# A change to a kernel

A Trainium2 kernel in raw Bass. Each change is traced through the code before it is run; then its result is given, and at the end why.

## The inputs

From the reference program:

~~~python
D_MODEL = 1024
BATCH = 1
SEQ = 1024
DEPTH = 1
CHUNK = 64
Q_BLOCK = 128
PLE_DIM = 256
DEEPNORM_ALPHA = (2 * DEPTH) ** 0.25
DEEPNORM_BETA = (8 * DEPTH) ** -0.25
LN_EPS = 1e-5
RMS_EPS = 1e-6
MIX_WIDTH = D_MODEL
HEAD_DIM = 64
POOL_WIDTH = MIX_WIDTH // 4
POOL_GROUPS = 4
POOL_GROUP_DIM = POOL_WIDTH // POOL_GROUPS
POOL_WINDOWS = (2, 4, 8, 16)
SSD_WIDTH = 3 * MIX_WIDTH // 8
SSD_HEADS = SSD_WIDTH // HEAD_DIM
SSD_GROUPS = 2
SSD_STATE = 128
SSD_CONV = 4
SSD_XBC_WIDTH = SSD_WIDTH + 2 * SSD_GROUPS * SSD_STATE
SB_WIDTH = MIX_WIDTH - POOL_WIDTH - SSD_WIDTH
SB_HEADS = SB_WIDTH // HEAD_DIM
COL_POOL = 0
COL_Z = COL_POOL + POOL_WIDTH
COL_XBC = COL_Z + SSD_WIDTH
COL_DT = COL_XBC + SSD_XBC_WIDTH
COL_Q = COL_DT + SSD_HEADS
COL_K = COL_Q + SB_WIDTH
COL_V = COL_K + SB_WIDTH
IN_COLS = COL_V + SB_WIDTH
D_FF = ((8 * D_MODEL // 3 + 255) // 256) * 256
FFN_CONV = 3
kernel_name = 'hybrid_pool_ssd_stickbreak_deepnorm_trunk'
_drawn_inputs = setup_inputs
def setup_inputs(seed: int = 0) -> dict:
    key = jax.random.key(seed)
    ks = jax.random.split(key, 26)
    def nrm(k, shape, scale):
        return jax.random.normal(k, shape, jnp.float32) * scale
    dt0 = jnp.exp(jax.random.uniform(ks[6], (DEPTH, SSD_HEADS), jnp.float32, np.log(1e-3), np.log(1e-1)))
    return {
        'x': nrm(ks[0], (BATCH, SEQ, D_MODEL), 1.0),
        'p': nrm(ks[1], (DEPTH, BATCH, SEQ, PLE_DIM), 1.0),
        'w_in': nrm(ks[2], (DEPTH, D_MODEL, IN_COLS), D_MODEL ** -0.5),
        'pool_w': nrm(ks[3], (DEPTH, POOL_GROUPS, POOL_GROUP_DIM, POOL_GROUP_DIM), POOL_GROUP_DIM ** -0.5),
        'pool_scale': 1.0 + nrm(ks[4], (DEPTH, POOL_WIDTH), 0.1),
        'ssd_conv_w': nrm(ks[5], (DEPTH, SSD_CONV, SSD_XBC_WIDTH), SSD_CONV ** -0.5),
        'ssd_conv_b': nrm(ks[7], (DEPTH, SSD_XBC_WIDTH), 0.01),
        'ssd_dt_bias': dt0 + jnp.log(-jnp.expm1(-dt0)),
        'ssd_a_log': jnp.log(jax.random.uniform(ks[8], (DEPTH, SSD_HEADS), jnp.float32, 1.0, 16.0)),
        'ssd_d': 1.0 + nrm(ks[9], (DEPTH, SSD_HEADS), 0.1),
        'ssd_norm_w': 1.0 + nrm(ks[10], (DEPTH, SSD_WIDTH), 0.05),
        'w_out': nrm(ks[11], (DEPTH, MIX_WIDTH, D_MODEL), MIX_WIDTH ** -0.5 * DEEPNORM_BETA),
        'ln1_g': 1.0 + nrm(ks[12], (DEPTH, D_MODEL), 0.05),
        'ln1_b': nrm(ks[13], (DEPTH, D_MODEL), 0.01),
        'ffn_w_up': nrm(ks[14], (DEPTH, D_MODEL, 2 * D_FF), D_MODEL ** -0.5),
        'ffn_conv_w': nrm(ks[15], (DEPTH, FFN_CONV, 2 * D_FF), FFN_CONV ** -0.5),
        'ffn_conv_b': nrm(ks[16], (DEPTH, 2 * D_FF), 0.01),
        'ffn_w_down': nrm(ks[17], (DEPTH, D_FF, D_MODEL), D_FF ** -0.5 * DEEPNORM_BETA),
        'ln2_g': 1.0 + nrm(ks[18], (DEPTH, D_MODEL), 0.05),
        'ln2_b': nrm(ks[19], (DEPTH, D_MODEL), 0.01),
        'ple_w_gate': nrm(ks[20], (DEPTH, D_MODEL, D_MODEL), D_MODEL ** -0.5),
        'ple_w_proj': nrm(ks[21], (DEPTH, PLE_DIM, D_MODEL), PLE_DIM ** -0.5 * DEEPNORM_BETA),
    }
def setup_inputs(seed=0):
    import zlib
    import numpy as np
    out = dict(_drawn_inputs(seed))
    spreads = {}
    factors = {'pool_scale': 2.836,
     'ssd_conv_b': 8.0,
     'ssd_d': 2.94,
     'ssd_norm_w': 3.986,
     'ln1_b': 5.434,
     'ffn_conv_b': 8.0,
     'ln2_b': 5.693}
    for name, (base, spread) in spreads.items():
        noise = np.random.default_rng([zlib.crc32(name.encode()), seed]).standard_normal(out[name].shape)
        drawn = base * np.exp(spread * noise) if base else spread * noise
        out[name] = __import__('jax').numpy.asarray(drawn.astype(out[name].dtype))
    for name, factor in factors.items():
        out[name] = (out[name] * factor).astype(out[name].dtype)
    return out
~~~

## The kernel

This version passes the check below. Parts that the changes do not touch are left out, as marked.

~~~python
from contextlib import ExitStack
import numpy as np
import concourse.bass as bass
from concourse import mybir
F32 = mybir.dt.float32
F32R = mybir.dt.float32r
I32 = mybir.dt.int32
SIGN = -2 ** 31
ALU = mybir.AluOpType
ACT = mybir.ActivationFunctionType
P = 128
D = 1024
S = 1024
HALF = 512
KT = D // P
MT = S // P
HEAD = 64
POOL_W = 256
SSD_W = 384
SSD_HEADS = 6
STATE = 128
CONV = 4
# ... lines 23 to 31 left out
SCALE = HEAD ** -0.5
PAIRS = 3
BIG = 3.0e38
NEG = -3.0e4
COL_Z = POOL_W
COL_XBC = COL_Z + SSD_W
COL_DT = COL_XBC + SSD_W + 4 * STATE
COL_Q = COL_DT + SSD_HEADS
# ... lines 40 to 46 stand in the diff
           "C": COL_XBC + SSD_W + 2 * STATE, "z": COL_Z, "p": 0}
TURNED = ["v0", "v1", "v2", "dt"]
UNITS = [("in", 0), ("in", 1)] + [("x", i) for i in range(KT)] + [("in", i) for i in range(2, len(IN_TILES))]
OUT_ORDER = [5, 6, 7, 0, 1, 3, 2, 4]
# ... lines 51 to 57 left out
UNIT = {u: n for n, u in enumerate(UNITS)}
RAWS = 2
RINGS = 3
RING_OF = {}
# ... lines 62 to 79 stand in the diff
    return n if n < UNIT[("x", 0)] else n - KT
def projection_plan():
    p = 0
    pro = []
# ... lines 84 to 90 left out
    by_step = []
    for g, window in enumerate(WINDOWS):
        pieces = []
        for i, name in enumerate(window):
# ... lines 95 to 114 stand in the diff
                used += cost[i]
                i += 1
            by_step.append(now)
        assert i == len(pieces)
    return pro, by_step
PROLOGUE, BY_STEP = projection_plan()
PLACE = {}
for _it in PROLOGUE + [x[0] for s in BY_STEP for x in s]:
    PLACE[(_it[1], _it[2]) if _it[0] != "turn" else ("turn%d" % _it[1], _it[2])] = _it[3]
DONE_AT = [[it for it, part, parts in s if part == parts - 1] for s in BY_STEP]
# ... lines 125 to 129 left out
SPLIT_AT = {}
for _r in range(5, len(IN_TILES)):
    SPLIT_AT.setdefault(STARTS[_r - 2] + 1, []).append(_r)
def evacuated_at(*names):
    return 1 + max(s for s, d in enumerate(DONE_AT) for it in d if it[:2] in names)
# ... lines 135 to 148 stand in the diff
def task_place(name):
    pairs = [t % 4 if t < TAIL else 2 + (t - TAIL) % 2 for t in range(len(TASKS))]
    t = TASKS.index(name)
    return pairs[t], pairs[:t].count(pairs[t])
# ... lines 153 to 159 left out
def build(nc, ctx, a, out):
    kb = 1024
    top = [2 * kb]
    def put(name, shape, dt=F32, at=None):
        size = -(-4 * int(np.prod(shape[1:])) // 32) * 32
        if at is None:
            at = top[0]
            top[0] += size
        assert at + size <= 229368, (name, at, size)
        return nc.alloc_sbuf_tensor_at(name, shape, dt, offset=at)
    def sem(name):
        return ctx.enter_context(nc.semaphore(name))
    raw = put("raw", [P, RAWS, D])
# ... lines 173 to 180 stand in the diff
    st = put("ln_stats", [P, MT, 16])
    x0 = top[0]
    xh = put("x_hi", [P, KT, S], F32R)
    xl = put("x_lo", [P, KT, S], F32R)
    mh = put("mix_hi", [P, KT, S], F32R, x0)
# ... lines 186 to 191 left out
    def over(name, shape, first, dt=F32, of=0):
        assert first + (4 * int(np.prod(shape[1:])) + of * kb) / (4 * kb) <= 28, name
        return put(name, shape, dt, slot0 + (4 * first + of) * kb)
    stage = over("x_stage", [P, KT, S], 0)
    ht = over("h_tiles", [P, len(H_TILES), S], 1)
    sets = [13, 7]
    qh = [over("q_hi%d" % i, [P, S], sets[i], F32R) for i in range(2)]
# ... lines 199 to 212 stand in the diff
    hs = over("states", [P, MT, SSD_W], 15)
    cb = over("cb", [P, 2, S], 18)
    wt = [over("decayed%d" % i, [P, 2, S], (20, 25)[i]) for i in range(2)]
    ce = [over("c_scaled%d" % i, [P, 2, S], (22, 13)[i]) for i in range(2)]
# ... lines 217 to 236 left out
    h2h = over("last_h_hi", [P, PER_CHUNK, S], 15, F32R)
    h2l = over("last_h_lo", [P, PER_CHUNK, S], 17, F32R)
    last_w = [[over("last_w%d%d" % (i, j), [P, D], s_, F32R) for j, s_ in enumerate(at)]
              for i, at in enumerate(((10, 23), (19, 20)))]
# ... lines 241 to 253 stand in the diff
    split_done = sem("split_done")
# ... lines 255 to 264 stand in the diff
    dt_v = sem("dt_v")
    dt_a = sem("dt_a")
    tap_done, conv_done, silu_done = sem("tap_done"), sem("conv_done"), sem("silu_done")
# ... lines 268 to 298 left out
    def wait_evacuated(eng, p):
        eng.wait_ge(p_free[p % 2], p // 2 + 1)
    def bank_of(p):
        return ps[:, p if p < 4 else p % 2, :]
    def unit_place(n, lo):
        kind, i = UNITS[n]
# ... lines 305 to 315 left out
    def wait_ring_free(eng, n, it=0):
        if n not in RING_OF or RING_OF[n] < RINGS:
            return
        kind, i = UNITS[BY_RING[RING_OF[n] - RINGS]]
        if kind == "in":
            eng.wait_ge(p_full, PLACE[(IN_TILES[i], 1)] + 1)
# ... lines 322 to 329 left out
    def hi(n, it=0):
# ... lines 331 to 335 left out
        nc.scalar.activation(unit_place(n, False), unit_raw(n), ACT.Copy).then_inc(hi_done, 1)
    def lo(n, it=0, eng=nc.vector):
# ... lines 338 to 346 left out
    def _(eng):
# ... lines 348 to 380 left out
        with eng.Fori(0, CHUNKS - 2) as it:
            for j in range(6):
# ... lines 383 to 385 left out
                src = a["u_up"][i + 4 * it] if kind == "up" else a["u_down"][i + 2 * it]
                eng.dma_start(raw[:, n % RAWS, :], src).then_inc(raw_in[n % RAWS], 16)
# ... lines 388 to 398 left out
    def _(eng):
        mm = nc.tensor.matmul
        def three(dst, w_hi, w_lo, x_hi, x_lo, first, last):
            mm(dst, w_hi, x_hi, start=first, stop=False)
            mm(dst, w_hi, x_lo, start=False, stop=False)
            return mm(dst, w_lo, x_hi, start=False, stop=last)
        def piece(it, part, parts):
            kind, name, h, p = it
            bank = bank_of(p)
            if part == 0 and p >= 4:
                wait_evacuated(eng, p - 2 if p >= 6 else p - 4)
            if kind == "tile":
# ... lines 411 to 415 left out
                for kt in range(part * KT // parts, (part + 1) * KT // parts):
                    c = slice(kt * P, (kt + 1) * P)
                    s_ = slice(h * HALF, (h + 1) * HALF)
                    if name == "dt":
                        mm(bank, wh[:, slot, c], xh[:, kt, s_], start=kt == 0, stop=False)
                        last = mm(bank, wh[:, slot, c], xl[:, kt, s_], start=False, stop=kt == KT - 1)
                    else:
                        last = three(bank, wh[:, slot, c], wl[:, slot, c], xh[:, kt, s_], xl[:, kt, s_],
                                     kt == 0, kt == KT - 1)
# ... lines 425 to 432 stand in the diff
                mm(bank[:, 0:DTN], table("tri_le"), sm[:, 5, :], start=True, stop=True)
                last = mm(bank[:, 64:64 + DTN], table("ones"), sm[:, 5, :], start=True, stop=True)
# ... lines 435 to 481 stand in the diff
            for kind, name, h, p in PROLOGUE[:4]:
                s_ = slice(h * HALF, (h + 1) * HALF)
                i = IN_TILES.index(name)
                last = three(bank_of(p), wh[:, i, c], wl[:, i, c], xh[:, kt, s_], xl[:, kt, s_],
                             kt == 0, kt == KT - 1)
                if kt == KT - 1:
                    last.then_inc(p_full, 1)
# ... lines 489 to 505 stand in the diff
            if before and name[:2] == "sp":
                eng.wait_ge(var_done, 1)
            elif before:
                eng.wait_ge(d_free[pair], before)
            return two(pair)
        def turn(dst, src):
            return nc.tensor.transpose(dst, src, table("ident"))
        def evacuated(name):
            pair, before = task_place(name)
            eng.wait_ge(d_free[pair], before + 1)
        def out_rows(m, kts):
# ... lines 517 to 521 left out
            for kt in kts:
# ... lines 523 to 525 left out
                elif kt < 5:
                    eng.wait_ge(ssd_split, (3, 2, 4).index(kt) + 1)
# ... lines 528 to 532 left out
        for name in TASKS:
# ... lines 534 to 558 left out
            dst = bank_pair(name)
# ... lines 560 to 628 left out
        def column_tile(item, slot, n, it=0, halves=(0, 1)):
# ... lines 630 to 672 left out
        def up(t, n, it=0):
# ... lines 674 to 690 left out
        def down(n, d, it=0):
            eng.wait_ge(split_done, n + 2 + 6 * it)
            eng.wait_ge(h_done, d // 8 + 2 + 2 * it)
            for k in range(16):
# ... lines 695 to 697 left out
                s_, c = slice(h * HALF, (h + 1) * HALF), slice(j * P, (j + 1) * P)
# ... lines 699 to 703 left out
        def last_down(n, d):
            def part(k, i):
                s_, c = slice(k // 8 * HALF, (k // 8 + 1) * HALF), slice(k % 8 * P, (k % 8 + 1) * P)
# ... lines 707 to 718 left out
            for k in range(16):
# ... lines 720 to 728 left out
                part(k, 3).then_inc(dn_full, 1)
# ... lines 730 to 732 left out
        def chunk(c, n, it=0):
# ... lines 734 to 747 left out
    def _(eng):
        act = nc.scalar.activation
        def evacuate(it):
            kind, name, h, p = it
            if kind == "sums" or (kind == "turn" and name == 3):
                return
            eng.wait_ge(p_full, p + 1)
# ... lines 755 to 782 stand in the diff
        hi(UNIT[("in", 3)])
# ... lines 784 to 808 stand in the diff
            if n in CONV_AT:
                j = CONV_AT.index(n)
                for hh_ in range(2):
                    wait_evacuated(eng, PLACE[(H_TILES[j], hh_)])
                if j:
                    eng.wait_ge(conv_done, j)
                act(cv[:, j, :], ht[:, j, :], ACT.Identity, scale=param("conv_w", 4 * j + 3),
                    bias=param("conv_b", j)).then_inc(tap_done, 1)
            if n == DT_AT + 1:
                eng.wait_ge(dt_v, 1)
                act(sm[:, 2, :], sm[:, 1, :], ACT.Exp).then_inc(dt_a, 1)
                eng.wait_ge(dt_a, 1)
                act(sm[:, 2, :], sm[:, 2, :], ACT.Ln, bias=1.0)
                act(sm[:, 4, :], param("a_log", 0, DTN), ACT.Exp).then_inc(dt_a, 1)
            if n == SUMS_AT:
# ... lines 824 to 835 stand in the diff
        meet(eng, 1)
        def task(name):
            eng.wait_ge(d_full, TASKS.index(name) + 1)
            pair = task_place(name)[0]
# ... lines 840 to 842 left out
        for g in range(2):
            src, free = task("bt%d" % g)
            act(bn[:, g, :, :].rearrange("p m n -> p (m n)"), src, ACT.Copy).then_inc(free, 1)
# ... lines 846 to 849 left out
        for g in range(2):
            src, free = task("cb%d" % g)
            act(cb[:, g, :], src, ACT.Copy).then_inc(free, 1)
        def exponents(h):
            eng.wait_ge(arg_done, h + 1)
            if h >= 4:
                eng.wait_ge(d_full, TASKS.index("yy0") + 1)
            elif h >= 2:
                eng.wait_ge(sb_split, 3)
                eng.wait_ge(d_full, TASKS.index("st3") + 1)
            act(wt[h // 2 % 2][:, h % 2, :], tmp[:, :], ACT.Exp).then_inc(wexp_done, 1)
            src, free = task("cu%d" % h)
            act(ce[h // 2 % 2][:, h % 2, :], src, ACT.Exp).then_inc(free, 1)
# ... lines 863 to 878 left out
        eng.wait_ge(d_full, TASKS.index("yy1") + 1)
        hi(UNIT[("out", 5)])
        hi(UNIT[("out", 6)])
        for k in range(2):
            src, free = task("po%d" % k)
            act(mh[:, k, :], src, ACT.Copy, scale=param("pool_scale", k)).then_inc(mixh, 1)
# ... lines 885 to 892 left out
        for k, unit in enumerate(OUT_ORDER[5:]):
# ... lines 894 to 896 left out
            act(mh[:, 2 + i, :], cv[:, i, :], ACT.Copy).then_inc(mixh, 1)
        def gain_bias(m):
            eng.wait_ge(t_full, m + 1)
            for kt in range(KT):
                last = act(acc[:, kt, m * P:(m + 1) * P], two(2 + m % 2)[:, kt * P:(kt + 1) * P], ACT.Identity,
                           scale=param("ln1_g", kt), bias=param("ln1_b", kt))
# ... lines 903 to 925 left out
        def tap(c, t, it=0):
# ... lines 927 to 935 left out
        def gate(c, i, it=0):
# ... lines 937 to 948 left out
        def chunk(c, n, it=0):
# ... lines 950 to 977 left out
        for h in range(2):
            eng.wait_ge(*((half_full, 1) if h == 0 else (u_full, LAST_UP + 1)))
            s_ = slice(h * HALF, (h + 1) * HALF)
            act(cf[:, 1, s_], two(LAST_UP % 2)[:, s_], ACT.Identity, scale=param("ff_w", 3 * (4 * c + 3) + 2),
                bias=param("ff_b", 4 * c + 3)).then_inc(half_tap, 1)
        for m in range(MT):
# ... lines 984 to 988 left out
            act(on[:, m % 4, :], two(m % 2), ACT.Identity, scale=st[:, m, 13:14],
                bias=st[:, m, 12:13]).then_inc(o_nrm, 1)
    @block.vector
    def _(eng):
        v = nc.vector
        chained = [0]
        def link(ins):
            chained[0] += 1
            ins.then_inc(dve_chain, 1)
            eng.wait_ge(dve_chain, chained[0])
        def evacuate(it):
            kind, name, h, p = it
            if kind == "sums":
                eng.wait_ge(p_full, p + 1)
                v.tensor_copy(sm[:, 6:8, :], ps[:, p % 2, 0:128].rearrange("p (k n) -> p k n", k=2)[:, :, 0:DTN]
                              ).then_inc(p_free[p % 2], 1)
                wait_evacuated(eng, p)
                v.tensor_tensor(sm[:, 8, :], sm[:, 7, :], sm[:, 6, :], ALU.subtract).then_inc(decay_done, 1)
            elif kind == "turn" and name == 3:
                eng.wait_ge(p_full, p + 1)
                f = slice(4 * h * SSD_HEADS, 4 * (h + 1) * SSD_HEADS)
                by_tile = lambda ap: ap.rearrange("p (m n) -> p m n", m=4)
                src = by_tile(ps[:, p % 2, :])
                link(v.tensor_tensor(by_tile(sm[:, 0, f]), src[:, :, 0:SSD_HEADS],
# ... lines 1013 to 1021 stand in the diff
        def split_dt(n):
            eng.wait_ge(hi_done, n + 1)
            second = lambda ap: ap.rearrange("p (k c) -> p k c", k=KT)[:, :, HEAD:HEAD + SSD_HEADS]
# ... lines 1025 to 1030 stand in the diff
        for it in PROLOGUE[:4]:
            evacuate(it)
        lo(UNIT[("in", 3)])
# ... lines 1034 to 1067 stand in the diff
                    split_dt(UNIT[("in", r)])
                else:
                    lo(UNIT[("in", r)])
            for j, at in enumerate(TAPS_AT):
                if n in at:
# ... lines 1073 to 1075 left out
                    ins = v.scalar_tensor_tensor(out=cv[:, j, b:], in0=ht[:, j, :S - b],
# ... lines 1077 to 1080 left out
                    else:
                        ins.then_inc(conv_done, 1)
            if n == DT_AT:
                wait_evacuated(eng, PLACE[("turn3", 1)])
                v.tensor_scalar(sm[:, 1, :].bitcast(I32), sm[:, 0, :].bitcast(I32), SIGN, None,
                                ALU.bitwise_or).then_inc(dt_v, 1)
            if n == DT_AT + 2:
# ... lines 1088 to 1090 left out
                v.scalar_tensor_tensor(out=sm[:, 5, :], in0=sm[:, 3, :], scalar=-1.0, in1=sm[:, 4, :],
                                       op0=ALU.mult, op1=ALU.mult).then_inc(dt_v, 1)
        meet(eng, 1)
        def task(name):
            eng.wait_ge(d_full, TASKS.index(name) + 1)
            pair = task_place(name)[0]
            return two(pair), d_free[pair]
        def evacuated(name):
            pair, before = task_place(name)
            eng.wait_ge(d_free[pair], before + 1)
        eng.wait_ge(dt_a, 4)
        for k in range(4):
            src, free = task("xt%d" % k)
            for c in range(2):
                ch = 2 * k + c
                ins = v.tensor_tensor(heads(xdt[:, ch, :]), heads(src[:, c * HALF:c * HALF + SSD_W]),
                                      per_head(3, ch), ALU.mult)
                (ins.then_inc(free, 1) if c else ins.then_inc(xdt_done, 1))
        def argument(h):
            src, _ = task("cu%d" % h)
            if h:
                eng.wait_ge(wexp_done, h)
            for c in range(MT):
                t = slice(c * P, (c + 1) * P)
                ins = v.scalar_tensor_tensor(out=tmp[:, t], in0=src[:, t],
                                             scalar=sm[:, 6, c * SSD_HEADS + h:c * SSD_HEADS + h + 1],
                                             in1=table("cap_le"), op0=ALU.subtract, op1=ALU.min)
            ins.then_inc(arg_done, 1)
        def decayed(h):
# ... lines 1120 to 1124 left out
            v.tensor_tensor(c_, c_, cv[:, 5 + g, :], ALU.mult).then_inc(wt_done, 1)
        def gated(i):
            src, free = task("yy%d" % i)
            eng.wait_ge(silu_done, 10)
            v.scalar_tensor_tensor(out=cv[:, i, :], in0=cv[:, i, :], scalar=param("ssd_d", i), in1=src,
                                   op0=ALU.mult, op1=ALU.add).then_inc(free, 1)
            evacuated("yy%d" % i)
            v.tensor_tensor(cv[:, i, :], cv[:, i, :], ht[:, 7 + i, :], ALU.mult).then_inc(hg_done, 1)
        for g in range(PAIRS):
            v.tensor_copy(mh[:, 5 + g, :], sb[:, g, :]).then_inc(mixh, 1)
        for k in range(4):
            src, free = task("st%d" % k)
            for c in range(2 if k < 3 else 1):
# ... lines 1138 to 1141 left out
                ins = v.tensor_tensor(hs[:, ch + 1, :], hs[:, ch + 1, :], src[:, c * HALF:c * HALF + SSD_W], ALU.add)
# ... lines 1143 to 1180 left out
        src, free = task("rm0")
# ... lines 1182 to 1244 left out
        def conv(c, t, it=0):
# ... lines 1246 to 1254 left out
        def product(c, i, it=0):
# ... lines 1256 to 1266 left out
        def add_down(c, it=0, by_half=False, ks=range(16)):
# ... lines 1268 to 1286 left out
        def chunk(c, n, it=0):
# ... lines 1288 to 1336 left out
        for m in range(MT):
# ... lines 1338 to 1345 left out
            v.scalar_tensor_tensor(out=st[:, m, 12:13], in0=st[:, m, 12:13], scalar=-1.0, in1=st[:, m, 13:14],
                                   op0=ALU.mult, op1=ALU.mult).then_inc(o_aff, 1)
# ... lines 1348 to 1350 left out
        v.tensor_tensor(on[:, m % 4, :], on[:, m % 4, :], lnb[:, :], ALU.add).then_inc(o_last, 1)
    @block.gpsimd
    def _(eng):
        g = nc.gpsimd
        chained = [0]
        def link(ins):
            chained[0] += 1
            ins.then_inc(pool_chain, 1)
            eng.wait_ge(pool_chain, chained[0])
        def doubled(dst, src, k, rows, done=None):
            link(g.tensor_copy(dst[rows, :k], src[rows, :k]))
            ins = g.tensor_tensor(dst[rows, k:], src[rows, k:], src[rows, :S - k], ALU.add)
            if done is None:
                link(ins)
            else:
                ins.then_inc(done, 1)
# ... lines 1367 to 1370 left out
        for ch in range(MT):
            if ch % 2:
                pair, before = task_place("xt%d" % (ch // 2))
                eng.wait_ge(d_free[pair], before + 1)
            else:
                eng.wait_ge(xdt_done, ch // 2 + 1)
            g.tensor_tensor(heads(xw[:, ch, :]), heads(xdt[:, ch, :]), per_head(8, ch),
                            ALU.mult).then_inc(xw_done, 1)
        every, upper = slice(0, P), slice(HEAD, P)
        def mean_and_rest(i):
            eng.wait_ge(pool_scaled, i + 1)
            link(g.tensor_tensor(pb[:, 0:16], pb[:, 0:16], table("pool_cnt")[:, 16 * i:16 * i + 16], ALU.mult))
            g.tensor_tensor(ht[:, 10 + i, :], pb[:, :], ht[:, 10 + i, :], ALU.subtract).then_inc(pooled, 1)
# ... lines 1384 to 1387 left out
        for k in range(PAIRS):
            eng.wait_ge(mixh, k + 1)
            g.tensor_tensor(ml[:, 5 + k, :], sb[:, k, :], mh[:, 5 + k, :].bitcast(F32),
                            ALU.subtract).then_inc(sb_split, 1)
# ... lines 1392 to 1400 left out
        for m in range(MT - 1):
            if m in GAIN_ON_VECTOR:
                eng.wait_ge(o_gain, GAIN_ON_VECTOR.index(m) + 1)
# ... lines 1404 to 1406 left out
            g.tensor_tensor(on[:, m % 4, :], on[:, m % 4, :], lnb[:, :], ALU.add).then_inc(o_bias, 1)
# ... lines 1408 to 1410 left out
def _tables():
    i, j = np.arange(P)[:, None], np.arange(P)[None, :]
    one = lambda c: np.broadcast_to(c, (P, P)).astype(np.float32)
    cnt = np.ones((P, P), np.float32)
    for tile in range(2):
# ... lines 1416 to 1424 stand in the diff
def _columns(v):
    return v.reshape(-1, P).T
def kernel(**inputs):
# ... lines 1428 to 1471 left out
~~~

## The check

Each version is built for the chip and then run in the instruction-level simulator with its race detector on. The run must end, and the outputs must be finite and agree with the reference within bounds. A version can fail by a data race, a semaphore race, a deadlock, NaN or inf, wrong values, a read of memory that it has not written, or a refusal by the build. The simulator fills memory that was never written with NaN and refuses most reads of bytes that still belong to an earlier tile.

## Change 1, to the kernel above

~~~diff
--- before.py
+++ after.py
@@ -40,7 +40,7 @@
 COL_K = COL_Q + 384
 COL_V = COL_K + 384
 H_TILES = ["x0", "x1", "x2", "B0", "B1", "C0", "C1", "z0", "z1", "z2", "p0", "p1"]
-WINDOWS = [["v1", "q1", "k1", "x0", "x1", "x2"], ["v2", "q2", "k2", "B0", "B1", "C0"],
+WINDOWS = [["x0", "v1", "q1", "k1", "x1", "x2"], ["B0", "v2", "q2", "k2", "B1", "C0"],
            ["dt", "C1", "z0", "z1", "z2", "p0", "p1"]]
 IN_TILES = ["v0", "q0", "k0"] + [t for w in WINDOWS for t in w]
 IN_COLS = {"q": COL_Q, "k": COL_K, "v": COL_V, "x": COL_XBC, "B": COL_XBC + SSD_W,
@@ -62,18 +62,21 @@
 for _n, _u in enumerate(UNITS):
     if _u[0] in ("in", "gate", "up", "down") and _n < len(UNITS) - 2:
         RING_OF[_n] = len(RING_OF)
-TABLES = ["ident", "ones", "tri_le", "mask_lt", "cap_lt", "cap_le", "neg_ge", "neg_lt",
+TABLES = ["ident", "ones", "tri_le", "cap_le", "cap_gt",
           "pool_cnt", "rms_0", "rms_1", "rms_2", "from_first", "from_last"]
-STEPS = [(g, qh, kb, hd) for g in range(PAIRS) for qh in range(2)
-         for kb in range(4 * qh + 3, -1, -1) for hd in range(2)]
-NSTEP = len(STEPS)
-PER_PAIR = NSTEP // PAIRS
-def first_col(n):
-    _, qh, kb, _ = STEPS[n]
-    return max(0, P * kb - HALF * qh)
-def on_diagonal(n):
-    _, qh, kb, _ = STEPS[n]
-    return kb >= 4 * qh
+Z_TICKS = (0, 3, 6, 14, 17, 20, 23, 25)
+BLOCK_TICK = {3: 6, 2: 17, 1: 23, 0: 27}
+PER_PAIR = 30
+NTICK = PAIRS * PER_PAIR
+Z_AT = {PER_PAIR * g + t: MT * g + i for g in range(PAIRS) for i, t in enumerate(Z_TICKS)}
+AV_TASKS = [(g, k, kb) for g in range(PAIRS) for k in (3, 2, 1, 0) for kb in range(2 * k + 1, -1, -1)]
+TASK_AT = {PER_PAIR * g + BLOCK_TICK[k] + 2 * k + 1 - kb: i for i, (g, k, kb) in enumerate(AV_TASKS)}
+TASKS_A_PAIR = len(AV_TASKS) // PAIRS
+LAG = 2
+def z_block(n):
+    return n // MT, MT - 1 - n % MT
+def weight_column(b):
+    return {7: 0, 6: 2048, 5: 3840, 4: 0, 3: 1280, 2: 2304, 1: 3072, 0: 3584}[b]
 def ple_item(kind, j):
     return (2 * j if j > 1 else j) + (0 if kind == "gate" else 1 if j > 1 else 2)
 def raw_place(n):
@@ -95,20 +98,22 @@
             for h in range(2):
                 it = ("tile", name, h, p)
                 p += 1
-                pieces += [(it, 0, 2), (it, 1, 2)]
+                pieces += [(it, part, 4) for part in range(4)]
             if name == "z2":
                 pieces.append((("sums", "sums", 0, p), 0, 1))
                 p += 1
-            if (name[0] == "q" and i == 1) or (name == "C1" and g == 2):
+            if (name[0] == "q" and i == 2) or (name == "C1" and g == 2):
                 for hh in range(2):
                     pieces.append((("turn", g + 1, hh, p), 0, 1))
                     p += 1
-        cost = [1 if it[0] == "sums" else 2 if it[0] == "turn" else 8 if it[1] == "dt" else 12
+        cost = [1 if it[0] == "sums" else 2 if it[0] == "turn" else 4 if it[1] == "dt" else 6
                 for it, _, _ in pieces]
+        share = [8 if PER_PAIR * g + s in TASK_AT or s in (3, 4, 5, 14) else 5 for s in range(PER_PAIR)]
         used, i = 0, 0
         for s in range(PER_PAIR):
             now = []
-            while i < len(pieces) and (used + cost[i] / 2 <= (s + 1) * sum(cost) / PER_PAIR or s == PER_PAIR - 1):
+            while i < len(pieces) and (used + cost[i] / 2 <= sum(share[:s + 1]) * sum(cost) / sum(share)
+                                       or s == PER_PAIR - 1):
                 if any(part == parts - 1 and it[3] == pieces[i][0][3] - 2 for it, part, parts in now):
                     break
                 now.append(pieces[i])
@@ -135,14 +140,14 @@
 CONV_AT, TAPS_AT = [], []
 for _name in H_TILES[:7]:
     CONV_AT.append(max([evacuated_at(("tile", _name)) + 1] + [t[-1] + 1 for t in TAPS_AT[-1:]]))
-    TAPS_AT.append([s for s in range(CONV_AT[-1] + 1, NSTEP) if s not in SPLIT_AT][:CONV - 1])
+    TAPS_AT.append([s for s in range(CONV_AT[-1] + 1, NTICK) if s not in SPLIT_AT][:CONV - 1])
 DT_AT = evacuated_at(("turn", 3)) + 1
 SUMS_AT = 2 + next(s for s, d in enumerate(DONE_AT) if any(it[0] == "sums" for it in d))
 GAIN_ON_VECTOR = (3, 5, 6, 7)
 LAST_UP = 2 * KT + 4 * CHUNKS - 1
 BY_RING = {r: n for n, r in RING_OF.items()}
-QK_ORDER = [(it[1], it[2]) for it in PROLOGUE + [i for d in DONE_AT for i in d]
-            if it[0] == "tile" and it[1][0] in "qk"]
+HI_ORDER = [(it[0], it[1], it[2]) for it in PROLOGUE + [i for d in DONE_AT for i in d]
+            if (it[0] == "tile" and it[1][0] in "qk") or (it[0] == "turn" and it[1] < PAIRS)]
 TASKS = ["xt0", "xt1", "bt0", "bt1", "xt2", "xt3", "st0", "st1", "st2", "st3", "cb0", "cb1", "cu0", "cu1",
          "cu2", "cu3", "yy0", "cu4", "cu5", "yy1", "po0", "po1", "yy2", "rm0", "sp0", "sp2"]
 TAIL = TASKS.index("rm0")
@@ -173,8 +178,8 @@
     wh = put("w_hi", [P, RINGS, D], F32R)
     wl = put("w_lo", [P, RINGS, D], F32R)
     tab = put("tables", [P, len(TABLES), P])
-    neg_ge = put("neg_ge_r", [P, P], F32R)
-    neg_lt = put("neg_lt_r", [P, P], F32R)
+    ul = put("weights_t_lo", [P, HALF], F32R)
+    zero = put("zero", [P, 1])
     pool_w = put("pool_w", [P, 2, P])
     par = put("params", [P, N_PARAMS])
     sm = put("small", [P, 10, DTN])
@@ -199,14 +204,12 @@
     ql = [over("q_lo%d" % i, [P, S], sets[i] + 1, F32R) for i in range(2)]
     kh = [over("k_hi%d" % i, [P, S], sets[i] + 2, F32R) for i in range(2)]
     kl = [over("k_lo%d" % i, [P, S], sets[i] + 3, F32R) for i in range(2)]
-    vn = [over("v_nat%d" % i, [P, MT, P], sets[i] + 4) for i in range(2)]
-    vt = over("v_t", [P, S], 12)
-    zs = over("z_scaled", [P, 3, HALF], 18)
-    sph = over("sp_hi", [P, 3, HALF], 18, F32R, 6)
-    spl = over("sp_lo", [P, 3, HALF], 18, F32R, 12)
-    na = over("abs_z", [P, 2, HALF], 18, F32, 18)
-    u = over("weights", [P, 2, HALF], 18, F32, 22)
-    sp = over("softplus", [P, HALF], 18, F32, 26)
+    vh = [over("v_hi%d" % i, [P, MT, P], sets[i] + 4, F32R) for i in range(2)]
+    vl = [over("v_lo%d" % i, [P, MT, P], sets[i] + 5, F32R) for i in range(2)]
+    vt = [over("v_t%d" % i, [P, S], sets[i] + 5) for i in range(2)]
+    dtt = over("dt_t", [P, S], sets[1] + 3)
+    wts = over("weights", [P, 5376], 19)
+    uh = over("weights_t_hi", [P, HALF], 19, F32R, 21)
     sb = over("sb_out", [P, PAIRS, S], 25)
     cv = over("conv", [P, 7, S], 0)
     bn = over("b_natural", [P, 2, MT, P], 13)
@@ -241,13 +244,17 @@
     ps = ctx.enter_context(nc.psum_tensor("ps", [P, 8, HALF], F32))
     def two(i):
         return ps[:, 2 * i:2 * i + 2, :].rearrange("p b n -> p (b n)")
+    def scores(hd):
+        return two(1 + hd)
+    def weights(hd, b):
+        c = weight_column(b) + hd * (b + 1) * P
+        return wts[:, c:c + (b + 1) * P]
     def table(name):
         return tab[:, TABLES.index(name), :]
     def param(name, i=0, n=1):
         c = PARAMS[name] + i
         return par[:, c:c + n]
     const_in = sem("const_in")
-    const_r = sem("const_r")
     x_raw = [sem("x_raw%d" % i) for i in range(KT)]
     raw_in = [sem("raw_in%d" % i) for i in range(RAWS)]
     hi_done = sem("hi_done")
@@ -255,10 +262,9 @@
     barrier = sem("barrier")
     p_full = sem("p_full")
     p_free = [sem("p_free%d" % i) for i in range(2)]
-    qk_hi = sem("qk_hi")
-    z_full, zs_done = sem("z_full"), sem("zs_done")
-    e_done, l_done, lo_done = sem("e_done"), sem("l_done"), sem("lo_done")
-    tri_full, u_done, w_done, av_done = sem("tri_full"), sem("u_done"), sem("w_done"), sem("av_done")
+    qkv_hi = sem("qkv_hi")
+    z_full, z_masked, beta_done, w_done = sem("z_full"), sem("z_masked"), sem("beta_done"), sem("w_done")
+    wt_full, wt_hi, wt_lo, av_done = sem("wt_full"), sem("wt_hi"), sem("wt_lo"), sem("av_done")
     o_out = sem("o_out")
     dve_chain = sem("dve_chain")
     pool_chain = sem("pool_chain")
@@ -425,8 +431,9 @@
             elif kind == "turn":
                 for hh_ in range(2):
                     wait_evacuated(eng, PLACE[(TURNED[name], hh_)])
+                src = dtt if TURNED[name] == "dt" else vt[name % 2]
                 for j in range(4):
-                    last = nc.tensor.transpose(bank[:, j * P:(j + 1) * P], vt[:, (4 * h + j) * P:(4 * h + j + 1) * P],
+                    last = nc.tensor.transpose(bank[:, j * P:(j + 1) * P], src[:, (4 * h + j) * P:(4 * h + j + 1) * P],
                                                table("ident"))
             else:
                 eng.wait_ge(dt_v, 2)
@@ -435,47 +442,48 @@
             if part == parts - 1:
                 last.then_inc(p_full, 1)
         def z_scores(n):
-            g, q_half, key, hd = STEPS[n]
-            if n % PER_PAIR == 0:
+            g, b = z_block(n)
+            if b == MT - 1:
                 for name in ("q%d" % g, "k%d" % g):
                     for h in range(2):
                         wait_evacuated(eng, PLACE[(name, h)])
-            if n >= 2:
-                eng.wait_ge(zs_done, n - 1)
-            r = slice(HEAD * hd, HEAD * hd + HEAD)
-            kc = slice(key * P, (key + 1) * P)
-            c0 = first_col(n)
-            qc = slice(q_half * HALF + c0, (q_half + 1) * HALF)
-            s_ = g % 2
-            three(ps[:, 2 + n % 2, c0:], kh[s_][r, kc], kl[s_][r, kc], qh[s_][r, qc], ql[s_][r, qc],
-                  True, True).then_inc(z_full, 1)
-        def suffix(n):
-            hd, c0 = STEPS[n][3], first_col(n)
-            first = STEPS[n][2] == 4 * STEPS[n][1] + 3
-            eng.wait_ge(lo_done, n + 1)
-            dst = ps[:, 4 + hd, c0:]
-            mm(dst, neg_ge[:, :], sph[:, n % 3, c0:], start=first, stop=False, skip_group_check=True)
-            mm(dst, neg_ge[:, :], spl[:, n % 3, c0:], start=False, stop=True,
-               skip_group_check=True).then_inc(tri_full, 1)
-        def rest_and_values(n):
-            g, q_half, key, hd = STEPS[n]
-            c0 = first_col(n)
-            eng.wait_ge(u_done, n + 1)
-            if key:
-                dst = ps[:, 4 + hd, c0:]
-                mm(dst, neg_lt[:, :], sph[:, n % 3, c0:], start=False, stop=False, skip_group_check=True)
-                mm(dst, neg_lt[:, :], spl[:, n % 3, c0:], start=False, stop=True, skip_group_check=True)
-            first = key == 4 * q_half + 3
-            o = 2 * g + q_half
-            if first and o >= 2:
-                eng.wait_ge(o_out, o - 1)
-            if first and q_half == 0:
+            if n:
+                eng.wait_ge(w_done, 2 * n)
+            s_, qc = g % 2, slice(b * P, (b + 1) * P)
+            for c0 in range(0, (b + 1) * P, HALF):
+                kc = slice(c0, min(c0 + HALF, (b + 1) * P))
+                for i, (q_, k_) in enumerate(((qh, kh), (qh, kl), (ql, kh))):
+                    for hd in range(2):
+                        r = slice(HEAD * hd, HEAD * hd + HEAD)
+                        last = mm(ps[:, 2 + 2 * hd + c0 // HALF, 0:kc.stop - c0], q_[s_][r, qc], k_[s_][r, kc],
+                                  start=i == 0, stop=i == 2)
+            last.then_inc(z_full, 1)
+        def turn_weights(i):
+            g, k, kb = AV_TASKS[i]
+            eng.wait_ge(w_done, 2 * (MT * g + MT - 2 * k))
+            if i:
+                eng.wait_ge(wt_lo, i)
+            for hd in range(2):
+                for j in range(2):
+                    if 2 * k + j >= kb:
+                        last = nc.tensor.transpose(ps[:, 6, (2 * hd + j) * P:(2 * hd + j + 1) * P],
+                                                   weights(hd, 2 * k + j)[:, kb * P:(kb + 1) * P], table("ident"))
+            last.then_inc(wt_full, 1)
+        def values(i):
+            g, k, kb = AV_TASKS[i]
+            eng.wait_ge(wt_lo, i + 1)
+            first = kb == 2 * k + 1
+            if first and i:
+                eng.wait_ge(o_out, 4 * g + 3 - k)
+            if first and k == 3:
                 for h in range(2):
                     wait_evacuated(eng, PLACE[("turn%d" % g, h)])
-            eng.wait_ge(w_done, n + 1)
-            r = slice(HEAD * hd, HEAD * hd + HEAD)
-            mm(ps[r, 6 + o % 2, c0:], vn[g % 2][:, key, r], u[:, n % 2, c0:], start=first, stop=True,
-               skip_group_check=True).then_inc(av_done, 1)
+            for hd in range(2):
+                c = slice(2 * hd * P + (P if first else 0), (2 * hd + 2) * P)
+                for j, (v_, u_) in enumerate(((vh, uh), (vh, ul), (vl, uh))):
+                    last = mm(ps[:, 7, c], v_[g % 2][:, kb, :], u_[:, c], start=first and hd == 0 and j == 0, stop=True,
+                              skip_group_check=True)
+            last.then_inc(av_done, 1)
         for kt in range(KT):
             eng.wait_ge(split_done, UNIT[("x", kt)] + 1)
             c = slice(kt * P, (kt + 1) * P)
@@ -489,17 +497,16 @@
         for it in PROLOGUE[4:]:
             if it[0] == "turn":
                 eng.wait_ge(const_in, 48)
-                eng.wait_ge(const_r, 1)
             piece(it, 0, 1)
-        for n in range(-2, NSTEP):
-            if n >= 0:
-                suffix(n)
-            if n + 2 < NSTEP:
-                z_scores(n + 2)
-            for pc in (BY_STEP[0] if n == -1 else BY_STEP[n] if n > 0 else []):
+        for t in range(NTICK + LAG):
+            if t in Z_AT:
+                z_scores(Z_AT[t])
+            if t - 1 in TASK_AT:
+                values(TASK_AT[t - 1])
+            if t in TASK_AT:
+                turn_weights(TASK_AT[t])
+            for pc in (BY_STEP[t] if t < NTICK else []):
                 piece(*pc)
-            if n >= 0:
-                rest_and_values(n)
         meet(eng, 1)
         def bank_pair(name):
             pair, before = task_place(name)
@@ -755,28 +762,28 @@
             bank = bank_of(p)
             s_ = slice(h * HALF, (h + 1) * HALF)
             if kind == "turn":
-                act(vn[name % 2][:, 4 * h:4 * h + 4, :].rearrange("p m n -> p (m n)"), bank,
-                    ACT.Copy).then_inc(p_free[p % 2], 1)
+                act(vh[name % 2][:, 4 * h:4 * h + 4, :].rearrange("p m n -> p (m n)"), bank,
+                    ACT.Copy).then_inc(qkv_hi, 1)
             elif name in H_TILES:
-                if name == "p1":
+                if name == "z2":
                     for hh_ in range(2):
                         wait_evacuated(eng, PLACE[("turn3", hh_)])
+                if name in ("p0", "p1"):
+                    eng.wait_ge(av_done, 2 * TASKS_A_PAIR)
                 act(ht[:, H_TILES.index(name), s_], bank, ACT.Copy).then_inc(p_free[p % 2], 1)
             elif name in TURNED:
                 g = TURNED.index(name)
-                if g:
-                    for hh_ in range(2):
-                        wait_evacuated(eng, PLACE[("turn%d" % (g - 1), hh_)])
-                act(vt[:, s_], bank, ACT.Copy).then_inc(p_free[p % 2], 1)
+                if name == "v2":
+                    eng.wait_ge(av_done, TASKS_A_PAIR)
+                dst = dtt if name == "dt" else vt[g % 2]
+                act(dst[:, s_], bank, ACT.Copy).then_inc(p_free[p % 2], 1)
             else:
                 g = int(name[1])
-                act((qh if name[0] == "q" else kh)[g % 2][:, s_], bank, ACT.Copy).then_inc(qk_hi, 1)
+                act((qh if name[0] == "q" else kh)[g % 2][:, s_], bank, ACT.Copy).then_inc(qkv_hi, 1)
         for n in range(UNIT[("in", 2)]):
             hi(n)
         eng.wait_ge(const_in, 48)
-        act(neg_ge[:, :], table("neg_ge"), ACT.Copy)
-        act(neg_lt[:, :], table("neg_lt"), ACT.Copy).then_inc(const_r, 1)
-        nc.scalar.preload_act_table_set("natural_log_exp_and_others")
+        nc.scalar.preload_act_table(ACT.Sigmoid)
         hi(UNIT[("in", 2)])
         for it in PROLOGUE[:4]:
             evacuate(it)
@@ -784,25 +791,35 @@
         hi(UNIT[("in", 4)])
         for it in PROLOGUE[4:]:
             evacuate(it)
-        for n in range(-2, NSTEP + 1):
-            if 0 <= n + 1 < NSTEP:
-                k, c0 = n + 1, first_col(n + 1)
-                eng.wait_ge(zs_done, k + 1)
-                act(na[:, k % 2, c0:], na[:, k % 2, c0:], ACT.Exp, scale=-1.0).then_inc(e_done, 1)
-                eng.wait_ge(e_done, k + 1)
-                act(na[:, k % 2, c0:], na[:, k % 2, c0:], ACT.Ln, bias=1.0).then_inc(l_done, 1)
-            if 0 <= n < NSTEP:
-                c0 = first_col(n)
-                eng.wait_ge(u_done, n + 1)
-                act(u[:, n % 2, c0:], u[:, n % 2, c0:], ACT.Exp).then_inc(w_done, 1)
-            if 0 <= n + 2 < NSTEP:
-                k, c0 = n + 2, first_col(n + 2)
-                eng.wait_ge(z_full, k + 1)
-                if k >= 3:
-                    eng.wait_ge(u_done, k - 2)
-                act(zs[:, k % 3, c0:], ps[:, 2 + k % 2, c0:], ACT.Copy, scale=SCALE)
-                act(na[:, k % 2, c0:], ps[:, 2 + k % 2, c0:], ACT.Abs, scale=SCALE).then_inc(zs_done, 1)
-            for it in (DONE_AT[n - 1] if 1 <= n <= NSTEP else []):
+        def sticks(n, hd):
+            _, b = z_block(n)
+            keys = (b + 1) * P
+            z = scores(hd)[:, 0:keys]
+            if hd == 0:
+                eng.wait_ge(z_masked, n + 1)
+            act(weights(hd, b), z, ACT.Sigmoid, scale=SCALE)
+            act(z, z, ACT.Sigmoid, scale=-SCALE).then_inc(beta_done, 1)
+        def outputs(g, k):
+            eng.wait_ge(av_done, TASKS_A_PAIR * g + sum(2 * j + 2 for j in range(k, 4)))
+            q = slice(2 * k * P, (2 * k + 2) * P)
+            act(sb[0:HEAD, g, q], ps[0:HEAD, 7, 0:2 * P], ACT.Copy)
+            act(sb[HEAD:P, g, q], ps[HEAD:P, 7, 2 * P:4 * P], ACT.Copy).then_inc(o_out, 1)
+        for n in range(NTICK + LAG):
+            if n in TASK_AT:
+                i = TASK_AT[n]
+                c0 = 0 if AV_TASKS[i][2] < 2 * AV_TASKS[i][1] + 1 else P
+                pair = lambda ap: ap.rearrange("p (h n) -> p h n", h=2)[:, :, c0:]
+                eng.wait_ge(wt_full, i + 1)
+                act(pair(uh[:, :]), pair(ps[:, 6, :]), ACT.Copy).then_inc(wt_hi, 1)
+            if n in Z_AT:
+                sticks(Z_AT[n], 0)
+                if z_block(Z_AT[n])[1] < 4:
+                    sticks(Z_AT[n], 1)
+            elif n - 1 in Z_AT and z_block(Z_AT[n - 1])[1] >= 4:
+                sticks(Z_AT[n - 1], 1)
+            if n - 2 in TASK_AT and AV_TASKS[TASK_AT[n - 2]][2] == 0:
+                outputs(*AV_TASKS[TASK_AT[n - 2]][:2])
+            for it in (DONE_AT[n - 1] if 1 <= n <= NTICK else []):
                 evacuate(it)
             for r in SPLIT_AT.get(n, []):
                 hi(UNIT[("in", r)])
@@ -824,12 +841,7 @@
                 eng.wait_ge(decay_done, 1)
                 act(sm[:, 8, :], sm[:, 8, :], ACT.Exp).then_inc(dt_a, 1)
                 act(sm[:, 9, :], sm[:, 7, :], ACT.Exp).then_inc(dt_a, 1)
-            if n >= 1 and STEPS[n - 1][2] == 0 and STEPS[n - 1][3] == 1:
-                g, q_half = STEPS[n - 1][:2]
-                eng.wait_ge(av_done, n)
-                act(sb[:, g, q_half * HALF:(q_half + 1) * HALF], ps[:, 6 + q_half, :],
-                    ACT.Copy).then_inc(o_out, 1)
-            if n == NSTEP - 1:
+            if n == NTICK + LAG - 1:
                 eng.wait_ge(conv_done, 7)
                 for j in range(3):
                     act(cv[:, j, :], cv[:, j, :], ACT.Silu).then_inc(silu_done, 1)
@@ -1013,9 +1025,15 @@
                                      by_tile(param("dt_bias", 4 * h * SSD_HEADS, 4 * SSD_HEADS)), ALU.add))
                 v.tensor_tensor(by_tile(sm[:, 0, f]), by_tile(sm[:, 0, f]), src[:, :, HEAD:HEAD + SSD_HEADS],
                                 ALU.add).then_inc(p_free[p % 2], 1)
+            elif kind == "turn":
+                eng.wait_ge(qkv_hi, HI_ORDER.index((kind, name, h)) + 1)
+                blocks = slice(4 * h, 4 * h + 4)
+                v.tensor_tensor(vl[name % 2][:, blocks, :].rearrange("p m n -> p (m n)"), bank_of(p),
+                                vh[name % 2][:, blocks, :].rearrange("p m n -> p (m n)").bitcast(F32),
+                                ALU.subtract).then_inc(p_free[p % 2], 1)
             elif kind == "tile" and name[0] in "qk":
                 g, s_ = int(name[1]), slice(h * HALF, (h + 1) * HALF)
-                eng.wait_ge(qk_hi, QK_ORDER.index((name, h)) + 1)
+                eng.wait_ge(qkv_hi, HI_ORDER.index((kind, name, h)) + 1)
                 hi_, lo_ = (qh, ql) if name[0] == "q" else (kh, kl)
                 v.tensor_tensor(lo_[g % 2][:, s_], bank_of(p), hi_[g % 2][:, s_].bitcast(F32),
                                 ALU.subtract).then_inc(p_free[p % 2], 1)
@@ -1025,6 +1043,7 @@
             h_, l_ = unit_place(n, False), unit_place(n, True)
             link(v.tensor_tensor(l_, unit_raw(n), h_.bitcast(F32), ALU.subtract))
             v.tensor_copy(second(h_), second(l_).bitcast(F32)).then_inc(split_done, 1)
+        link(v.memset(zero[:, :], 0.0))
         for n in range(UNIT[("in", 2)] + 1):
             lo(n)
         eng.wait_ge(const_in, 48)
@@ -1034,34 +1053,37 @@
         lo(UNIT[("in", 4)])
         for it in PROLOGUE[4:]:
             evacuate(it)
-        for n in range(-2, NSTEP + 1):
-            if 0 <= n < NSTEP:
-                c0, hd = first_col(n), STEPS[n][3]
-                eng.wait_ge(tri_full, n + 1)
-                if n >= 2:
-                    eng.wait_ge(av_done, n - 1)
-                ins = v.tensor_tensor(u[:, n % 2, c0:], zs[:, n % 3, c0:], ps[:, 4 + hd, c0:], ALU.add)
-                if on_diagonal(n):
-                    link(ins)
-                    d = u[:, n % 2, c0:c0 + P]
-                    ins = v.tensor_tensor(d, d, table("cap_lt"), ALU.min)
-                ins.then_inc(u_done, 1)
-            if 0 <= n + 1 < NSTEP:
-                k, c0 = n + 1, first_col(n + 1)
-                eng.wait_ge(l_done, k + 1)
-                if k:
-                    eng.wait_ge(lo_done, k)
-                link(v.scalar_tensor_tensor(out=sp[:, c0:], in0=zs[:, k % 3, c0:], scalar=0.0,
-                                            in1=na[:, k % 2, c0:], op0=ALU.max, op1=ALU.add))
-                if on_diagonal(k):
-                    d = sp[:, c0:c0 + P]
-                    link(v.tensor_tensor(d, d, table("mask_lt"), ALU.mult))
-                if k >= 3:
-                    eng.wait_ge(av_done, k - 2)
-                link(v.tensor_copy(sph[:, k % 3, c0:], sp[:, c0:]))
-                v.tensor_tensor(spl[:, k % 3, c0:], sp[:, c0:], sph[:, k % 3, c0:].bitcast(F32),
-                                ALU.subtract).then_inc(lo_done, 1)
-            for it in (DONE_AT[n - 1] if 1 <= n <= NSTEP else []):
+        def remains(n, hd):
+            _, b = z_block(n)
+            keys = (b + 1) * P
+            z = scores(hd)[:, 0:keys]
+            eng.wait_ge(beta_done, 2 * n + hd + 1)
+            link(v.tensor_tensor_scan(z[:, ::-1], z[:, ::-1], zero[:, 0:1].broadcast_to([P, keys]), 1.0,
+                                      ALU.mult, ALU.add))
+            w = weights(hd, b)[:, 0:keys - 1]
+            v.tensor_tensor(w, w, z[:, 1:keys], ALU.mult).then_inc(w_done, 1)
+        for n in range(NTICK + LAG):
+            if n in Z_AT:
+                b = z_block(Z_AT[n])[1]
+                eng.wait_ge(z_full, Z_AT[n] + 1)
+                c0 = b % 4 * P
+                z = ps[:, 2 + b // 4:5 + b // 4:2, c0:c0 + P]
+                v.tensor_tensor(z, z, table("cap_gt").unsqueeze(1).broadcast_to([P, 2, P]),
+                                ALU.min).then_inc(z_masked, 1)
+            if n in TASK_AT:
+                i = TASK_AT[n]
+                c0 = 0 if AV_TASKS[i][2] < 2 * AV_TASKS[i][1] + 1 else P
+                pair = lambda ap: ap.rearrange("p (h n) -> p h n", h=2)[:, :, c0:]
+                eng.wait_ge(wt_hi, i + 1)
+                v.tensor_tensor(pair(ul[:, :]), pair(ps[:, 6, :]), pair(uh[:, :]).bitcast(F32),
+                                ALU.subtract).then_inc(wt_lo, 1)
+            if n - 1 in Z_AT:
+                remains(Z_AT[n - 1], 0)
+                if z_block(Z_AT[n - 1])[1] < 4:
+                    remains(Z_AT[n - 1], 1)
+            elif n - 2 in Z_AT and z_block(Z_AT[n - 2])[1] >= 4:
+                remains(Z_AT[n - 2], 1)
+            for it in (DONE_AT[n - 1] if 1 <= n <= NTICK else []):
                 evacuate(it)
             for r in SPLIT_AT.get(n, []):
                 if IN_TILES[r] == "dt":
@@ -1416,9 +1438,8 @@
         for half in range(2):
             w = (2, 4, 8, 16)[2 * tile + half]
             cnt[HEAD * half:HEAD * half + HEAD, 16 * tile:16 * tile + 16] = w / np.minimum(np.arange(16) + 1, w)
-    t = {"ident": one(i == j), "ones": one(i >= 0), "tri_le": one(i <= j), "mask_lt": one(i < j),
-         "cap_lt": np.where(i < j, BIG, NEG), "cap_le": np.where(i <= j, BIG, NEG),
-         "neg_ge": -one(i >= j), "neg_lt": -one(i < j),
+    t = {"ident": one(i == j), "ones": one(i >= 0), "tri_le": one(i <= j),
+         "cap_le": np.where(i <= j, BIG, NEG), "cap_gt": np.where(i > j, BIG, NEG / SCALE),
          "rms_0": one(j < HEAD), "rms_1": one((i < HEAD) == (j < HEAD)), "rms_2": one(j >= HEAD),
          "from_first": one(i == 0), "from_last": one(i == P - 1), "pool_cnt": cnt}
     return np.concatenate([t[k].astype(np.float32) for k in TABLES], axis=1)
~~~

### Trace

1. The diff in order.
 - `WINDOWS` is reordered. The tables lose the four mask/neg entries and gain `cap_gt`.
 - `STEPS` gives way to `Z_TICKS`, `BLOCK_TICK`, `AV_TASKS` and `TASK_AT`.
 - The planner cuts tiles in four parts. `HI_ORDER` replaces `QK_ORDER`.
 - SBUF: `ul`, `zero`, `vh`/`vl`, two `vt`, `dtt`, `wts` and `uh` are new. `zs`, `sph`, `spl`, `na`, `u` and `sp` go.
 - PSUM: scores in banks 2-5, turned weights in bank 6, outputs in bank 7.
 - Semaphores: `qkv_hi`, `z_masked`, `beta_done`, `wt_full`, `wt_hi`, `wt_lo`; `o_out` gets new counts.
 - TensorE: `z_scores`, `turn_weights`, `values`, and a tick loop.
 - ScalarE: `sticks`, `outputs`, and a tick loop.
 - VectorE: `remains`, mask, low parts, and a tick loop.

2. Space. Is `wts` clear of `sb`? From slot 19, 5376·4 = 21504 bytes = 21 KiB. `uh` sits 21 KiB in and takes 2 KiB, ending 23 KiB past slot 19, below slot 25 (24 KiB on). In the fixed area, two [P, P] tensors and three tables go (2560 bytes), while `ul` and `zero` add 2080. Closed.

3. Weight columns. Blocks 7, 6, 5 take 0-2048, 2048-3840 and 3840-5376; blocks 4 to 0 reuse 0-3840. Can block 4 overwrite block 7 early? The k=3 tasks are at ticks 6 to 13. Block 4 is scored at tick 14, and `sticks` waits on `z_masked`, which waits on `z_full`. That increment is on a matmul issued after the tick-13 transposes. The Trainium skill's TensorE page says matmuls complete in program order, and a transpose is a matmul. Closed.

4. Arithmetic. Queries are on partitions and keys on columns. `cap_gt` holds BIG where i > j and NEG/SCALE elsewhere, so masked keys give sigmoid(-30000) = 0 and a complement of 1. The reversed scan with initial 1.0 yields suffix products, and `z[:, 1:keys]` multiplies each weight by the product of later keys. The last key of a tile is masked for every query, so leaving its weight unmultiplied costs nothing. The scan and the product each have one PSUM tensor input.

5. PSUM accumulation in bank 7. `start=first and hd == 0 and j == 0` fires once per k. The skill's PSUM page says this clears bits over the whole bank on the written quadrants, here all four. The columns of hd 1 and the half first reached at kb = 2k then overwrite, and later matmuls add. The page's warning about a second clear inside a group does not bite, since there is only one start. Closed.

6. Bank 6 and `uh`/`ul`. `turn_weights(i)` waits `wt_lo` ≥ i, so VectorE's read is over; that read waited on `wt_hi`, so ScalarE's is over too. `values(i-1)` precedes `turn_weights(i)` on TensorE, so `wt_full` covers the old reads of `uh` and `ul`. No race here.

7. Score handshakes for the first trips. `z_scores(1)` at tick 3 waits `w_done` ≥ 2; `remains(0, 0)` and `remains(0, 1)` are in VectorE ticks 1 and 2. At tick 6, `turn_weights(0)` needs `w_done` ≥ 2·(8-6) = 4, and block 6 finishes in VectorE ticks 4 and 5. At tick 17 the threshold is 8, and block 4 finishes at ticks 15 and 16. These advance.

8. Output handshake. `values` for a first key block has `if first and i: eng.wait_ge(o_out, 4 * g + 3 - k)`. ScalarE increments `o_out` in `outputs`, called where `n - 2 in TASK_AT and AV_TASKS[TASK_AT[n - 2]][2] == 0`, after the `uh` copy of the same tick. Can the copy hold back the output that TensorE needs?
 - k=3 to k=2: the last task is at tick 13, so `outputs(0, 3)` is in ScalarE tick 15. Tick 15 is not in `TASK_AT`, so no copy stands before it; `av_done` ≥ 8 is met by `values` in TensorE tick 14. The first `values` of k=2 is in tick 18 and needs `o_out` ≥ 1. Passes.
 - k=2 to k=1: k=2 tasks run from 17 (kb=5) to 22 (kb=0). k=1 tasks run 23 (kb=3), 24 (kb=2), 25, 26. `outputs(0, 2)` is therefore in ScalarE tick 24, which does have a task.

9. Tick 24 by hand. Indices: k=3 has tasks 0-7, k=2 has 8-13, tick 23 is task 14, tick 24 is task 15.
 - TensorE, tick 24: `values(14)` is first, through `if t - 1 in TASK_AT`. It is (0, 1, 3), and kb = 3 = 2k+1, so `first` holds. It waits `o_out` ≥ 0+3-1 = 2. Only afterwards does `turn_weights(15)` raise `wt_full` to 16.
 - ScalarE, tick 24: 24 is in `TASK_AT`, so `eng.wait_ge(wt_full, 16)` comes first. `outputs(0, 2)`, which raises `o_out` from 1 to 2, stands below it in the same iteration.
 
 TensorE needs `o_out` = 2 before issuing the transposes; ScalarE needs those transposes before issuing the instruction that makes `o_out` = 2. Each queue is in order. `av_done` ≥ 14 for that output was already met, since `values(13)` ran in TensorE tick 23, but ScalarE never reaches it.

10. Does anything else break the circle? The printed increments of `o_out` are only the one in `outputs`, and its earlier calls supply one (tick 15). VectorE touches neither `o_out` nor `wt_full`; in tick 24 it waits `wt_hi` ≥ 16 and stops as well. The same shape recurs at tick 28: `values` of task (0, 0, 1) needs `o_out` ≥ 3, while ScalarE tick 28 first waits on the transposes of the tick-28 task.

11. Remaining places, briefly. `vl[i]` shares bytes with `vt[i]`; half h of `vl` is written only after the transposes of that half, and `v2` waits `av_done` ≥ 20 before refilling the first buffer. `dtt` lies on `kl[1]`, last read in pair 1, and dt tiles come in window 2 at ticks of 60 and up. `p0`/`p1` wait `av_done` ≥ 40. No fault found there. The circle in step 9 does not use the lines left out of the planner.

12. Weighing. Numerics, space and bank use trace clean. The crossed waits at tick 24 follow from program order alone and hold on every schedule, in the first head pair, before any output is formed. The forecast is a run that stops with TensorE on `o_out` and ScalarE on `wt_full`.

Verdict before the run: it deadlocks (chance of passing: 4 in 100).

### Result

The version deadlocked.

~~~text
DeadlockException: Deadlock detected!
simulate(): machine quiescent with 42 timeline(s) still parked — deadlock:
  core 0 I-1055: parked on SemWait { wait: SyncWait { sync_type: semaphore, id: 126, ant_name: Some("o_out"), wait_mode: sem_ge_imm, wait_value: Some(2), wait_reg: None }, receive_overhead_ns: 29 }
  core 0 I-170: parked on SemWait { wait: SyncWait { sync_type: semaphore, id: 112, ant_name: Some("split_done"), wait_mode: sem_ge_imm, wait_value: Some(19), wait_reg: None }, receive_overhead_ns: 0 }
  core 0 I-5463: parked on SemWait { wait: SyncWait { sync_type: semaphore, id: 122, ant_name: Some("wt_full"), wait_mode: sem_ge_imm, wait_value: Some(16), wait_reg: None }, receive_overhead_ns: 8 }
[cut]
~~~

## Trying a fix

Step 9 found this: I-1055 is TensorE in `values(14)` on `o_out` ≥ 2, and I-5463 is ScalarE on `wt_full` ≥ 16. Calling `outputs` before the `uh` copy also frees tick 28, step 10's `o_out` ≥ 3; delaying TensorE's start would reshape the schedule.

~~~diff
--- before.py
+++ after.py
@@ -806,4 +806,6 @@
             act(sb[HEAD:P, g, q], ps[HEAD:P, 7, 2 * P:4 * P], ACT.Copy).then_inc(o_out, 1)
         for n in range(NTICK + LAG):
+            if n - 2 in TASK_AT and AV_TASKS[TASK_AT[n - 2]][2] == 0:
+                outputs(*AV_TASKS[TASK_AT[n - 2]][:2])
             if n in TASK_AT:
                 i = TASK_AT[n]
@@ -818,6 +820,4 @@
             elif n - 1 in Z_AT and z_block(Z_AT[n - 1])[1] >= 4:
                 sticks(Z_AT[n - 1], 1)
-            if n - 2 in TASK_AT and AV_TASKS[TASK_AT[n - 2]][2] == 0:
-                outputs(*AV_TASKS[TASK_AT[n - 2]][:2])
             for it in (DONE_AT[n - 1] if 1 <= n <= NTICK else []):
                 evacuate(it)
~~~

At tick 24 ScalarE now needs only `av_done` ≥ 14, supplied by `values(13)` in TensorE tick 23, whose `wt_lo` ≥ 14 comes from VectorE tick 22. Tick 28 likewise needs 18 from `values(17)` in tick 27. No count or byte changes. The remaining risk is a later fault, since the first run stopped in the first head pair: the planner's left-out lines, the ring of splits, or the numerics. These look sound where printed. Chance of passing: 77 in 100.

The patched version passed the check.

The pass confirms that both crossings are gone: `outputs(0, 2)` and `outputs(0, 1)` stay in ticks 24 and 28 but run before the `uh` copy. The patched version was not run on a chip. The patch cures the fault and keeps the whole change; it gives up only the old place of the output in its tick, which stood behind that tick's `uh` copy and behind its `sticks` calls (as in ticks 15 and 30). No further place needs mending, as every `outputs` call goes through the moved lines.

## Why change 1 failed

The deciding rule comes from the code: each engine's program holds the increment that the other needs behind its own wait, so no schedule can open the circle.

The earlier kernel used two output banks and waited only for `o - 1`, so an output had a whole query half of slack. A chip would hang too, since the Trainium skill's hang page names unsatisfiable semaphore waits as a cause.

The trace in hindsight. Steps 8, 9 and 10 decided it, and they hold. Step 12's "before any output is formed" is too wide, since `outputs(0, 3)` had already run in tick 15, as step 8 says. The recurrence at tick 28 in step 10 also follows from the code (`o_out` ≥ 3 against `wt_full` ≥ 20), but the failing run never got there; the patched version removes it as well, because that output now stands ahead of the tick's copy. Step 11 leaned on left-out planner lines; the pass of the patched version shows no fault there under the simulator.

To carry over. When a software-pipelined loop is re-timed and an accumulator drops to a single bank, list for one tick each engine's waits and increments in program order, at a transition where the next block's tasks follow without a gap. Check that the output copy is not queued behind work that the waiting engine issues later.
